# A change to a kernel

A Trainium2 kernel in Tile for eight cores. Each change is traced through the code before it is run; then its result is given, and at the end why.

## The inputs

From the reference program:

~~~python
D_MODEL = 1024
BATCH = 1
SEQ = 512
DEPTH = 1
N_HEADS = 8
HEAD_DIM = 64
ATTN_WIDTH = N_HEADS * HEAD_DIM
IDX_HEADS = 4
IDX_DIM = 64
TOPK_MAX = 256
Q_BLOCK = 128
POOL_WINDOWS = (2, 4, 8, 16)
POOL_GROUPS = 4
POOL_GROUP_DIM = 128
POOL_WIDTH = POOL_GROUPS * POOL_GROUP_DIM
D_FF = 2816
CONV_WIDTH = 3
EPS = 1e-6
N_MOD = 6
IN_SIZES = (ATTN_WIDTH, ATTN_WIDTH, ATTN_WIDTH,
            IDX_HEADS * IDX_DIM, IDX_DIM, IDX_HEADS,
            POOL_WIDTH,
            D_MODEL, D_MODEL)
IN_TOTAL = sum(IN_SIZES)
kernel_name = "hybrid_dsa_pool_convffn_block"
_drawn_inputs = setup_float32
def setup_float32(seed: int = 0) -> dict:
    key = jax.random.key(0)
    ks = jax.random.split(key, 20)
    f = jnp.float32
    D = D_MODEL
    nrm = lambda k, shape, fan: jax.random.normal(k, shape, f) * (fan ** -0.5)
    return {
        "x": jax.random.normal(ks[0], (BATCH, SEQ, D), f),
        "c": jax.random.normal(ks[1], (BATCH, D), f),
        "w_ada": nrm(ks[2], (DEPTH, D, N_MOD * D), D) * 0.5,
        "b_ada": jax.random.normal(ks[3], (DEPTH, N_MOD * D), f) * 0.02,
        "norm1_g": 1.0 + 0.05 * jax.random.normal(ks[4], (DEPTH, D), f),
        "w_in": nrm(ks[5], (DEPTH, D, IN_TOTAL), D),
        "q_norm_g": 1.0 + 0.05 * jax.random.normal(ks[6], (DEPTH, HEAD_DIM), f),
        "k_norm_g": 1.0 + 0.05 * jax.random.normal(ks[7], (DEPTH, HEAD_DIM), f),
        "w_attn_br": nrm(ks[8], (DEPTH, ATTN_WIDTH, D), ATTN_WIDTH),
        "w_pool_grp": nrm(ks[9], (DEPTH, POOL_GROUPS, POOL_GROUP_DIM, POOL_GROUP_DIM), POOL_GROUP_DIM),
        "pool_scale": 1.0 + 0.1 * jax.random.normal(ks[10], (DEPTH, POOL_WIDTH), f),
        "w_pool_br": nrm(ks[11], (DEPTH, POOL_WIDTH, D), POOL_WIDTH),
        "w_out": nrm(ks[12], (DEPTH, D, D), D),
        "norm2_g": 1.0 + 0.05 * jax.random.normal(ks[13], (DEPTH, D), f),
        "w_up": nrm(ks[14], (DEPTH, D, 2 * D_FF), D),
        "conv_w": nrm(ks[15], (DEPTH, CONV_WIDTH, 2 * D_FF), CONV_WIDTH),
        "conv_b": jax.random.normal(ks[16], (DEPTH, 2 * D_FF), f) * 0.02,
        "w_down": nrm(ks[17], (DEPTH, D_FF, D), D_FF),
    }
def setup_float32(seed=0):
    import zlib
    import numpy as np
    out = dict(_drawn_inputs(seed))
    spreads = {}
    factors = {'norm1_g': 3.005,
     'q_norm_g': 8.0,
     'k_norm_g': 8.0,
     'pool_scale': 3.569,
     'norm2_g': 3.736,
     'conv_b': 8.0}
    for name, (base, spread) in spreads.items():
        noise = np.random.default_rng([zlib.crc32(name.encode()), seed]).standard_normal(out[name].shape)
        drawn = base * np.exp(spread * noise) if base else spread * noise
        out[name] = __import__('jax').numpy.asarray(drawn.astype(out[name].dtype))
    for name, factor in factors.items():
        out[name] = (out[name] * factor).astype(out[name].dtype)
    return out
def setup_inputs():
    return {k: jnp.asarray(v).astype(jnp.bfloat16) for k, v in setup_float32(0).items()}
~~~

## The kernel

This version passes the check below. Parts that the changes do not touch are left out, as marked.

~~~python
import ml_dtypes
import numpy as np
import concourse.bass as bass
import concourse.tile as tile
from concourse import mybir
BF = mybir.dt.bfloat16
F32 = mybir.dt.float32
I16 = mybir.dt.int16
I32 = mybir.dt.int32
A = mybir.AluOpType
AF = mybir.ActivationFunctionType
X = mybir.AxisListType.X
ALL = ("core_a", "core_b", "hbm")
NEG = -1e30
MASKED = -1e37
TAKEN = -(2.0**126)
HUGE = 3e38
STEPS = (343.0, 49.0, 7.0, 1.0)
SPAN = 2401.0
EPS = 1e-6
def input_shard_spec():
    return {
        "x": (None, ALL, None),
        "c": (None, ALL),
        "w_ada": (None, ALL, None),
        "w_attn_br": (None, None, ALL),
        "w_pool_br": (None, None, ALL),
    }
def _constants():
    eye = np.eye(128, dtype=np.float32)
    p = np.arange(128)
    ident = np.concatenate([eye, eye[:, :64] + eye[:, 64:]], 1)
    negi = np.where(eye[:, :64] + eye[:, 64:] > 0, NEG, 0.0)
    base = np.concatenate([ident, negi], 1)
    eye2 = ident[:, 128:192]
    later = np.concatenate([p[:, None] <= p[None, :], np.ones((128, 384))], 1)
    search = np.concatenate([np.tile(eye2, (1, 2)), -1024 * eye2, TAKEN * eye2, later], 1)
    sel = np.zeros((8, 128, 32), np.float32)
    for r in range(8):
        top = p < 64
        many = 64 * r + p % 64 >= 128
        sel[r, :, 0] = np.where(top, -1e-37, 1e-37)
        sel[r, :, 1] = many
        sel[r, :, 2] = np.where(many, TAKEN / 2, HUGE)
        sel[r, :, 3] = 1
        j = [np.where(top, 1, 2), np.where(top, 3, 4), np.where(top, 5, 6)]
        for c in range(3):
            sel[r, :, 4 + c] = j[c] * STEPS[0] + 0.5 - 2
            sel[r, :, 8 + c] = 256 if c == 2 else 384
            for i in range(3):
                sel[r, :, 12 + 4 * i + c] = j[c] * (STEPS[i + 1] - STEPS[i])
        sel[r, :, 7] = 1 - 2
        sel[r, :, 24:32] = np.arange(8)
    band = np.zeros((8, 128, 272), np.float32)
    for r in range(8):
        w = 2 << (r // 2)
        s, t = p[:, None], p[None, :]
        inside = (t >= s) & (t - s < w)
        band[r, :, 0:128] = inside / np.minimum(t + 1, w) - eye
        band[r, :, 128:256] = inside / w - eye
        e = np.arange(16)[None, :]
        band[r, :, 256:272] = (e + 128 - s < w) / w
    key = np.arange(512)
    causal = np.zeros((8, 64, 1024), np.float32)
    for r in range(8):
        late = key[None, :] > (64 * r + np.arange(64))[:, None]
# ... lines 67 to 74 left out
    return (
        base.astype(bf), band.astype(bf), causal.astype(bf), aug.astype(bf),
        np.tile(eye2, (1, 2)).astype(np.float32), search.astype(bf), sel,
    )
def kernel(tc: tile.TileContext, ins: dict, outs: list) -> None:
    nc = tc.nc
    V, S, T, P = nc.vector, nc.scalar, nc.tensor, nc.gpsimd
# ... lines 82 to 85 left out
    with tc.sbuf_pool(name="sb", bufs=1) as sb, tc.psum_pool(name="ps", bufs=1) as pp, tc.manual_schedule():
        def sbt(shape, dt, name, tag=None):
            return sb.tile(shape, dt, name=name, tag=tag or name)
        def bank(i, name, shape=(128, 512), dt=F32):
            return pp.tile(list(shape), dt, name=name, tag=f"bank{i}")
        def load(dst, src):
            nc.sync.dma_start(out=dst, in_=src)
        zero = sbt([128, 512], BF, "zero")
# ... lines 94 to 97 left out
        ct = sbt([128, 1], BF, "ct")
        load(ct[:], ins["c"].rearrange("o p -> p o"))
        wa = sbt([128, 6144], BF, "wa")
        wad = ins["w_ada"][0]
        load(wa[:, 0:2048], wad[:, 0:2048])
        xo = sbt([64, 1024], BF, "xo")
        S.dma_start(out=xo[:], in_=ins["x"][0])
        cb = sbt([128, 256], BF, "cb")
        load(cb[:], base_d[:, :])
        ident, i2, negi = cb[:, 0:128], cb[:, 128:192], cb[:, 192:256]
        veca = sbt([56, 128], BF, "veca")
        def rows(name):
            return ins[name].rearrange("o (k p) -> (o k) p", p=128)
        S.dma_start(out=veca[0:8, :], in_=rows("norm1_g"))
        S.dma_start(out=veca[8:56, :], in_=rows("b_ada"))
        w_in = ins["w_in"][0].rearrange("(k p) n -> p k n", p=128)
        widx = sbt([128, 8, 324], BF, "widx")
        load(widx[:], w_in[:, :, 1536:1860])
        pid = nc.sync.partition_id()
        causal = sbt([64, 1024], BF, "causal")
        load(causal[:], causal_d[bass.ds(pid, 1), :, :].rearrange("o p f -> (o p) f"))
        i2f = sbt([128, 128], F32, "i2f")
        load(i2f[:], i2f_d[:, :])
        wq = sbt([128, 8, 256], BF, "wq")
        gqk = sbt([64, 2], BF, "gqk")
# ... lines 123 to 125 left out
        csr = sbt([128, 768], BF, "csr")
        i2b, cntz, takz, later = csr[:, 0:128], csr[0:64, 128:192], csr[0:64, 192:256], csr[:, 256:768]
        csl = sbt([128, 32], F32, "csl")
        wg = sbt([128, 8, 256], BF, "wg")
# ... lines 130 to 135 left out
        wup = sbt([128, 8, 704], BF, "wup")
        wout = sbt([128, 8, 1024], BF, "wout")
        w_down = ins["w_down"][0].rearrange("(r q) n -> q r n", r=8)
        wd = [sbt([128, 8, 1024], BF, f"wd{j}") for j in range(2)]
        def gate(dst):
            P.memset(dst, 0.0)
        def load_heads():
            for i, off in enumerate((0, 512, 1024, 1860)):
                load(wq[:, :, 64 * i : 64 * i + 64], w_in[:, :, bass.ds(pid * 64 + off, 64)])
            load(csr[:], search_d[:, :])
            load(csl[:], sel_d[bass.ds(pid, 1), :, :].rearrange("o p f -> (o p) f"))
            load(gqk[:, 0:1], ins["q_norm_g"].rearrange("o p -> p o"))
            load(gqk[:, 1:2], ins["k_norm_g"].rearrange("o p -> p o"))
            aug = aug_d[bass.ds(pid, 1), :, :].rearrange("o p f -> (o p) f")
            load(qT[64:66, :], aug[:, 0:512])
            load(kT[64:66, :], aug[:, 512:1024])
            load(band[:], band_d[bass.ds(pid, 1), :, :].rearrange("o p f -> (o p) f"))
        def load_branches():
            load(vecb[0:8, :], rows("norm2_g"))
            load(vecb[8:12, :], rows("pool_scale"))
            load(cvv[0:2, :], ins["conv_b"].rearrange("o (h n) -> (o h) n", h=2)[:, bass.ds(pid * 352, 352)])
            cwd = ins["conv_w"][0].rearrange("j (h n) -> j h n", h=2)
            for j in range(3):
                load(cvv[2 + 2 * j : 4 + 2 * j, :], cwd[j, :, bass.ds(pid * 352, 352)])
            for i, off in enumerate((2372, 3396)):
                load(wg[:, :, 128 * i : 128 * i + 128], w_in[:, :, bass.ds(pid * 128 + off, 128)])
            load(wgrp[:], ins["w_pool_grp"][0].rearrange("g c d -> c g d"))
            load(wpb[:], ins["w_pool_br"][0].rearrange("(g d) n -> d g n", d=128))
            load(wa[:, 2048:6144], wad[:, 2048:6144])
            for h in range(2):
                load(wbr[64 * h : 64 * h + 64, :, :], ins["w_attn_br"][0].rearrange("(r d) n -> d r n", d=64))
            for h in range(2):
                load(xh[64 * h : 64 * h + 64, :], ins["x"][0, :, 512 * h : 512 * h + 512])
            w_up = ins["w_up"][0].rearrange("(k p) n -> p k n", p=128)
            for h in range(2):
                load(wup[:, :, 352 * h : 352 * h + 352], w_up[:, :, bass.ds(pid * 352 + 2816 * h, 352)])
            load(wout[:], ins["w_out"][0].rearrange("(k p) n -> p k n", p=128))
        def load_down(j, parts):
            n = 128 if j < 2 else 96
            for c in parts:
                load(wd[j][0:n, 2 * c : 2 * c + 2, :], w_down[128 * j : 128 * j + n, 2 * c : 2 * c + 2, :])
        mg1 = sbt([128, 8, 16], F32, "mg1")
        mg2 = sbt([128, 8, 32], F32, "mg2")
        hT = sbt([128, 8, 8, 64], BF, "hT")
        kiT = sbt([128, 8, 2, 64], BF, "kiT")
        pooled = sbt([64, 8, 512], BF, "pooled")
        mk = sbt([64, 8, 512], BF, "mk")
        oall = sbt([128, 8, 256], BF, "oall")
        mT = sbt([128, 8, 64], BF, "mT")
        h2T = [sbt([128, 8, 256], BF, f"h2T{i}") for i in range(2)]
        actA = [sbt([128, 8, 64], BF, f"actA{j}") for j in range(3)]
        fall = [sbt([128, 8, 256], BF, f"fall{j}") for j in range(2)]
        shared = [mg1, mg2, hT, kiT, pooled, mk, oall, mT, *h2T, *actA, *fall]
        G = [list(range(8))]
        with tc.collective(replica_groups=G, shared_outs=[t[:] for t in shared], sems=17) as cc:
            sems = list(cc.sems)
            warm_count = [0]
            def warm(b, n):
                warm_count[0] += 1
                t = bank(b, f"warm{warm_count[0]}")
                for _ in range(n):
                    T.matmul(t[:], lhsT=zero[:, 0:128], rhs=zero[:], start=True, stop=True)
            def send(dst, src, pattern="R p f -> S p R f"):
                s = sems.pop(0)
                return dst, s, cc.remote_dma_broadcast_einops(dst, src, remote_sem=s, repeat=pattern)
            def send_all(dst, src):
                s = sems.pop(0)
                return dst, s, cc.remote_dma_broadcast_einops(dst, src, remote_sem=s, rearrange="R p S f -> S p R f")
            def recv(handle):
                dst, s, inc = handle
                cc.wait_inc(s, inc, acquire=[dst])
# ... lines 207 to 212 left out
            def mod_partials(ps, first, n):
                for t in range(n):
                    for h in range(2):
                        T.matmul(
                            ps[:, t : t + 1], lhsT=wa[:, 128 * (first + t) : 128 * (first + t) + 128],
                            rhs=scp[:, h : h + 1], start=h == 0, stop=h == 1,
                        )
# ... lines 220 to 222 left out
            V.tensor_copy(mp1[:], psm[:])
            x_mg1 = send(mg1[:], mp1[:])
            gate(wq[0:1, 0, 0:1])
            load_heads()
            qb = sbt([128, 2, 2, 128], BF, "qb")
            P.memset(qb[:], 0.0)
            junk = sbt([128, 1024], BF, "junk")
            ss = sbt([64, 1], F32, "ss")
            S.activation(junk[0:64, :], xo[:], AF.Square, accum_out=ss[:])
            mhalf = sbt([128, 8], F32, "mhalf")
            V.memset(mhalf[:], -0.5)
            ms = sbt([64, 1], F32, "ms")
            V.tensor_scalar(out=ms[:], in0=ss[:], scalar1=1.0 / 1024, scalar2=EPS, op0=A.mult, op1=A.add)
            rstd = sbt([64, 1], F32, "rstd")
            P.tensor_tensor(out=rstd[:], in0=ms[:], in1=mhalf[0:64, 0:1], op=A.pow)
            recv(x_mg1)
            i2w = sbt([128, 4, 128], F32, "i2w")
            for i, step in enumerate(STEPS):
                P.tensor_scalar(out=i2w[:, i, :], in0=i2f[:], scalar1=step, scalar2=0.0, op0=A.mult, op1=A.add)
            dg = sbt([64, 2, 64], BF, "dg")
            V.tensor_scalar(out=dg[:, 0, :], in0=ident[0:64, 0:64], scalar1=rstd[:], scalar2=None, op0=A.mult)
            V.scalar_tensor_tensor(
                out=dg[:, 1, :], in0=ident[0:64, 0:64], scalar=rstd[:], in1=dg[:, 0, :], op0=A.mult, op1=A.subtract
            )
            psv = bank(2, "psv", (128, 56), BF)
            T.transpose(psv[:], veca[:], ident[0:56, 0:56])
            vt = sbt([128, 56], F32, "vt")
            S.copy(vt[:], psv[:])
            psx = bank(1, "psx")
            for k in range(8):
                for h in range(2):
# ... lines 254 to 286 left out
            def rows_of(src, k):
                return src[k // 4][:, 64 * (k % 4) : 64 * (k % 4) + 64]
# ... lines 289 to 291 left out
            def index_keys(which):
                for n in which:
                    src, k = parts[n]
                    for g in range(2):
                        T.matmul(
                            psk[64 * g : 64 * g + 64, :], lhsT=widx[:, k, 256:320], rhs=rows_of(src, k),
                            start=n == 0, stop=n == 15,
                        )
# ... lines 300 to 320 left out
            V.tensor_tensor(out=kp[:, 1, :], in0=psk[:], in1=kp[:, 0, :], op=A.subtract)
            x_ki = send(kiT[:].rearrange("p r h t -> p r (h t)"), kp[:].rearrange("p h t -> p (h t)"))
            x_h = [
                send(hT[:, 4 * i : 4 * i + 4, :, :], hhi[i][:].rearrange("p (k t) -> p k t", k=4), "R p k t -> S p k R t")
                for i in range(2)
            ]
            warm(7, 8)
            for g in range(2):
                rs = slice(64 * g, 64 * g + 64)
                for m in range(2):
                    S.copy(qb[rs, 0, m, rs], psi[m][rs, :])
                    V.tensor_tensor(out=qb[rs, 1, m, rs], in0=psi[m][rs, :], in1=qb[rs, 0, m, rs], op=A.subtract)
            wp = sbt([128, 2], F32, "wp")
            for g in range(2):
                rs = slice(64 * g, 64 * g + 64)
                V.tensor_copy(wp[rs, :], psw[rs, :].rearrange("p (j g) -> p j g", g=2)[:, :, g])
            recv(x_ki)
            for x in x_h:
                recv(x)
            gate(vecb[0:1, 0:1])
            load_branches()
            psl = [bank((5, 1)[j], f"psl{j}") for j in range(2)]
            for j in range(2):
                for n, (qh, kh) in enumerate(((0, 0), (1, 0), (0, 1))):
                    T.matmul(psl[j][:], lhsT=qb[:, qh, j, :], rhs=kiT[:, :, kh, :], start=n == 0, stop=n == 2)
            s0 = sbt([128, 512], F32, "s0")
            r1 = sbt([128, 512], F32, "r1")
            V.tensor_scalar(out=s0[:], in0=psl[0][:], scalar1=0.0, scalar2=wp[:, 0:1], op0=A.max, op1=A.mult)
            S.activation(r1[:], psl[1][:], AF.Relu)
            V.scalar_tensor_tensor(out=s0[:], in0=r1[:], scalar=wp[:, 1:2], in1=s0[:], op0=A.mult, op1=A.add)
            psq = {}
            ssq = sbt([128, 4, 2], F32, "ssq")
            vu = sbt([128, 4, 128], BF, "vu")
            qk = sbt([128, 4, 128], BF, "qk")
            def project(i):
                if i % 2 == 0:
                    psq[i // 2] = bank((0, 1)[i // 2], f"psq{i // 2}")
                p, o = psq[i // 2], 256 * (i % 2)
                for k in range(8):
                    T.matmul(
                        p[:, o : o + 256], lhsT=hT[:, k, 2 * i : 2 * i + 2, :].rearrange("p r t -> p (r t)"),
                        rhs=wq[:, k, :], start=k == 0, stop=k == 7,
                    )
            def squares(i):
                p, o = psq[i // 2], 256 * (i % 2)
                for j in range(2):
                    S.activation(
                        junk[:, 0:64], p[:, o + 64 * j : o + 64 * j + 64], AF.Square, accum_out=ssq[:, i, j : j + 1]
                    )
            def values(j):
                S.copy(
                    vu[:, 2 * j : 2 * j + 2, :], psq[j][:].rearrange("p (i c) -> p i c", i=2)[:, :, 128:256]
                )
            rq = sbt([128, 8], F32, "rq")
            rq2 = sbt([128, 8], F32, "rq2")
            def root():
                P.tensor_scalar(
                    out=rq[:], in0=ssq[:].rearrange("p i j -> p (i j)"), scalar1=1.0 / 64, scalar2=EPS,
                    op0=A.mult, op1=A.add,
                )
                P.tensor_tensor(out=rq2[:], in0=rq[:], in1=mhalf[:], op=A.pow)
            plo = sbt([64, 512], BF, "plo")
            x_pool = []
            def pool():
                psp = bank(3, "psp", (64, 512))
                for i in range(4):
                    T.matmul(
                        psp[:, 128 * i : 128 * i + 128], lhsT=vu[:, i, 64:128],
                        rhs=band[:, 0:128] if i == 0 else band[:, 128:256], start=True, stop=i == 0,
                    )
                    if i:
                        T.matmul(
                            psp[:, 128 * i : 128 * i + 16], lhsT=vu[:, i - 1, 64:128], rhs=band[:, 256:272],
                            start=False, stop=True,
                        )
                S.copy(plo[:], psp[:])
                x_pool.append(send(pooled[:], plo[:]))
            gq32 = sbt([64, 2], F32, "gq32")
            S.activation(gq32[:, 0:1], gqk[:, 0:1], AF.Copy, scale=0.125)
            S.copy(gq32[:, 1:2], gqk[:, 1:2])
            pst = []
            def normalise(i):
                p = psq[i // 2]
                for j in range(2):
                    o = 256 * (i % 2) + 64 * j
                    S.activation(
                        qk[:, i, 64 * j : 64 * j + 64], p[:, o : o + 64], AF.Copy,
                        scale=rq2[:, 2 * i + j : 2 * i + j + 1],
                    )
                if not pst:
                    pst.append(bank(3, "pst", (64, 2, 512), BF))
                for j in range(2):
                    T.transpose(pst[0][:, j, 128 * i : 128 * i + 128], qk[:, i, 64 * j : 64 * j + 64], ident)
            def heads(j):
                S.activation((qT, kT)[j][0:64, :], pst[0][:, j, :], AF.Copy, scale=gq32[:, j : j + 1])
            vt2 = sbt([128, 12], F32, "vt2")
            vt3 = sbt([128, 3, 8], F32, "vt3")
            def vectors():
                psv2 = bank(3, "psv2", (128, 12), BF)
                T.transpose(psv2[:], vecb[:], ident[0:12, 0:12])
                S.copy(vt2[:], psv2[:])
                psv3 = bank(3, "psv3", (128, 3, 8), BF)
                for j in range(3):
                    n = 128 if j < 2 else 96
                    T.transpose(psv3[0:n, j, :], cvv[:, 128 * j : 128 * j + n], ident[0:8, 0:8])
                for j in range(3):
                    n = 128 if j < 2 else 96
                    S.copy(vt3[0:n, j, :], psv3[0:n, j, :])
            tg = sbt([128, 2, 512], F32, "tg")
            psg = {}
            def gates(j, half):
                if half == 0:
                    psg[j] = bank(7, f"psg{j}")
                for k in range(4 * half, 4 * half + 4):
                    T.matmul(
                        psg[j][:], lhsT=wg[:, k, 128 * j : 128 * j + 128], rhs=hT[:, k, :, :],
                        start=k == 0, stop=k == 7,
                    )
                if half:
                    S.activation(tg[:, j, :], psg[j][:], AF.Tanh, scale=0.5)
            wgT = sbt([128, 4, 128], BF, "wgT")
            wps = sbt([128, 4, 128], BF, "wps")
            def groups():
                psgt = bank(3, "psgt", (128, 4, 128), BF)
                for g in range(4):
                    T.transpose(psgt[:, g, :], wgrp[:, g, :], ident)
                S.copy(wgT[:], psgt[:])
                for g in range(4):
                    P.tensor_scalar(
                        out=wps[:, g, :], in0=wpb[:, g, :], scalar1=vt2[:, 8 + g : 9 + g], scalar2=0.0,
                        op0=A.mult, op1=A.add,
                    )
            weff = sbt([64, 8, 128], BF, "weff")
            def pool_weights(b):
                pse = bank(3, f"pse{b}", (64, 4, 128))
                for r in range(4):
                    g, h = (4 * b + r) // 2, r % 2
                    T.matmul(
                        pse[:, r, :], lhsT=wgT[:, g, 64 * h : 64 * h + 64], rhs=wps[:, g, :], start=True, stop=True
                    )
                S.copy(weff[:, 4 * b : 4 * b + 4, :], pse[:])
            psm2 = []
            mp2 = sbt([128, 32], F32, "mp2")
            def rest_of_mod(q):
                if not psm2:
                    psm2.append(bank(3, "psm2", (128, 32)))
                mod_partials(psm2[0][:, 8 * q : 8 * q + 8], 16 + 8 * q, 8)
                if q == 3:
                    S.copy(mp2[:], psm2[0][:])
            project(0)
            am = sbt([128, 1], F32, "am")
            V.tensor_reduce(out=am[:], in_=s0[:], op=A.max, axis=X, apply_absolute_value=True)
            pss = bank(6, "pss")
            T.matmul(pss[:], lhsT=i2b[0:64, :], rhs=causal[:, 0:512], start=True, stop=False)
            T.matmul(pss[:], lhsT=i2f[:], rhs=s0[:], start=False, stop=True)
            pn = bank(2, "pn", (128, 8))
            T.matmul(pn[:, 0:1], lhsT=i2f[:], rhs=am[:], start=True, stop=True)
            squares(0)
            project(1)
            sbf = sbt([128, 512], BF, "sbf", tag="x1b")
            S.copy(sbf[:], pss[:])
            scr = sbt([128, 4, 512], BF, "scr", tag="grow")
            ja, jb, z, zsel = scr[:, 0, :], scr[:, 1, :], scr[0:64, 2, :], scr[0:64, 3, :]
            sg = sbt([128, 1], F32, "sg")
            S.activation(ja[:], pss[:], AF.Sign, bias=csl[:, 0:1], accum_out=sg[:])
            bound = sbt([128, 1], BF, "bound")
            V.tensor_copy(bound[:], pn[:, 0:1])
            kb = sbt([128, 1], F32, "kb")
            V.tensor_copy(kb[:], bound[:].bitcast(I16))
            p1 = sbt([128, 1], F32, "p1")
            V.tensor_scalar(out=p1[:], in0=kb[:], scalar1=2.0, scalar2=3.0 - SPAN, op0=A.mult, op1=A.add)
            p2 = sbt([128, 4], F32, "p2")
            V.tensor_scalar(out=p2[:], in0=csl[:, 4:8], scalar1=kb[:], scalar2=None, op0=A.subtract)
            flip = sbt([128, 512], I16, "flip", tag="mg")
            key = sbt([128, 512], I16, "key", tag="h2")
            V.tensor_scalar(
                out=flip[:], in0=sbf[:].bitcast(I16), scalar1=0.0, scalar2=32767.0, op0=A.is_lt, op1=A.mult
            )
            V.tensor_tensor(out=key[:], in0=flip[:], in1=sbf[:].bitcast(I16), op=A.bitwise_xor)
            e0 = sbt([128, 1], F32, "e0")
            V.tensor_scalar(out=e0[:], in0=sg[:], scalar1=-256.0, scalar2=None, op0=A.is_ge)
            T.matmul(pn[:, 1:2], lhsT=i2f[:], rhs=e0[:], start=True, stop=True)
            V.tensor_scalar(out=z[:], in0=key[0:64, :], scalar1=0.0, scalar2=None, op0=A.is_equal)
            t4 = [sbt([128, 4], F32, f"t4{i}") for i in range(4)]
            ep = sbt([128, 1], F32, "ep")
            V.tensor_scalar(out=ep[:], in0=pn[:, 1:2], scalar1=1.5, scalar2=p1[:], op0=A.is_ge, op1=A.mult)
            V.tensor_scalar(out=t4[0][:], in0=p2[:], scalar1=ep[:], scalar2=None, op0=A.add)
            nz = sbt([64, 2], F32, "nz")
            rz = sbt([64, 1], F32, "rz")
            zT = sbt([128, 4, 64], BF, "zT")
            zs = sbt([64, 512], BF, "zs", tag="finb2")
            work0 = sbt([64, 512], F32, "work0", tag="x1")
            work1 = sbt([64, 512], F32, "work1", tag="r1")
            psz, psr = [], []
            def zeros1():
                psz.append(bank(4, "psz", (128, 4, 64), BF))
                for j in range(4):
                    T.transpose(psz[0][:, j, :], z[:, 128 * j : 128 * j + 128], ident[0:64, 0:64])
                S.copy(zT[:], psz[0][:])
            def zeros2():
                psr.append(bank(5, "psr", (64, 512)))
                for j in range(4):
                    T.matmul(
                        psr[0][:, 128 * j : 512], lhsT=zT[:, j, :], rhs=later[:, 0 : 512 - 128 * j],
                        start=j == 0, stop=False,
                    )
                T.matmul(psr[0][:], lhsT=cntz, rhs=z[:], start=False, stop=True)
            def zeros3():
                S.activation(zs[:], psr[0][:], AF.Sign, bias=rz[:], scale=-1.0)
                S.activation(zsel[:], zs[:], AF.Relu, scale=-TAKEN)
                P.tensor_tensor(out=work1[:], in0=work0[:], in1=zsel[:], op=A.subtract)
            gaps = [
                [lambda: squares(1), lambda: values(0), zeros1, lambda: project(2)],
                [lambda: squares(2), zeros2, lambda: project(3)],
                [lambda: squares(3), lambda: values(1), root, lambda: gates(0, 0)],
                [zeros3, pool, lambda: gates(0, 1)],
            ]
            for i in range(4):
                acc = sbt([128, 3], F32, f"acc{i}")
                ind = sbt([128, 3], F32, f"ind{i}")
                S.activation(ja[:], key[:], AF.Sign, bias=t4[i][:, 2:3], scale=-1.0, accum_out=acc[:, 2:3])
                for c in range(2):
                    V.tensor_scalar(
                        out=jb[:], in0=key[:], scalar1=t4[i][:, c : c + 1], scalar2=None, op0=A.is_le, op1=A.add,
                        accum_out=acc[:, c : c + 1],
                    )
                if i == 0:
                    V.tensor_scalar(
                        out=nz[:, 0:1], in0=pn[0:64, 1:2], scalar1=1.0, scalar2=csl[0:64, 1:2],
                        op0=A.not_equal, op1=A.mult,
                    )
                    V.tensor_scalar(out=nz[:, 1:2], in0=nz[:, 0:1], scalar1=-1.0, scalar2=None, op0=A.mult)
                    V.tensor_scalar(
                        out=rz[:], in0=sg[0:64, :], scalar1=-0.5, scalar2=-128.0 - 1023.5, op0=A.mult, op1=A.add
                    )
                if i < 3:
                    pre = sbt([128, 4], F32, f"pre{i}")
                    V.tensor_tensor(out=pre[:], in0=t4[i][:], in1=csl[:, 12 + 4 * i : 16 + 4 * i], op=A.add)
                V.tensor_tensor(out=ind[:], in0=acc[:], in1=csl[:, 8:11], op=A.is_le)
                if i == 0:
                    S.copy(work0[:], pss[0:64, :])
                for step in gaps[i]:
                    step()
                for c in range(3):
                    T.matmul(
                        pn[:, 2 + i : 3 + i], lhsT=i2w[:, i, :], rhs=ind[:, c : c + 1], start=c == 0, stop=c == 2
                    )
                if i < 3:
                    V.tensor_tensor(
                        out=t4[i + 1][:], in0=pre[:], in1=pn[:, 2 + i : 3 + i].to_broadcast([128, 4]), op=A.add
                    )
            hi = sbt([64, 1], F32, "hi")
            V.scalar_tensor_tensor(
                out=hi[:], in0=pn[0:64, 5:6], scalar=t4[3][0:64, 3:4], in1=nz[:, 0:1], op0=A.add, op1=A.mult
            )
            above = sbt([64, 512], BF, "above", tag="finb")
            ch = sbt([64, 1], F32, "ch")
            V.tensor_scalar(
                out=above[:], in0=key[0:64, :], scalar1=hi[:], scalar2=None, op0=A.is_gt, op1=A.add, accum_out=ch[:]
            )
            work = sbt([64, 512], F32, "work")
            V.scalar_tensor_tensor(
                out=work[:], in0=above[:], scalar=TAKEN, in1=work1[:], op0=A.mult, op1=A.add
            )
            more = sbt([64, 4], F32, "more")
            V.tensor_scalar(
# ... lines 587 to 597 left out
            V.match_replace(work[:], m8[:], work[:], TAKEN)
            T.matmul(pn[0:1, 6:7], lhsT=more[:, 2:3], rhs=csl[0:64, 3:4], start=True, stop=True)
            flag = sbt([1, 1], I32, "flag")
            S.copy(flag[:], pn[0:1, 6:7])
            wide = nc.values_load(flag[:], engines=[mybir.EngineType.DVE], min_val=0, max_val=64)
            with tc.If(wide > 0):
                for i in range(16):
                    src = work0 if i == 0 else work
                    V.max(m8[:], src[:])
                    V.match_replace(work[:], m8[:], src[:], TAKEN)
            mask = sbt([64, 512], BF, "mask")
            V.scalar_tensor_tensor(
                out=mask[:], in0=work[:], scalar=csl[0:64, 2:3], in1=causal[:, 512:1024], op0=A.is_gt, op1=A.max
            )
            x_mk = send(mk[:], mask[:])
            for i in range(4):
                normalise(i)
            for j in range(2):
                heads(j)
            vectors()
            groups()
            for half in range(2):
                gates(1, half)
            S.activation(tiny[:], tiny[:], AF.Exp)
            pssc = [bank(b, f"pssc{i}") for i, b in enumerate((4, 5, 0, 1))]
            for i in range(4):
                w = 128 * (i + 1)
                T.matmul(pssc[i][:, 0:w], lhsT=qT[:, 128 * i : 128 * i + 128], rhs=kT[:, 0:w], start=True, stop=False)
            recv(x_mk)
            gate(wd[0][0:1, 0, 0:1])
            load_down(0, range(4))
            for i in (3, 2, 1, 0):
                w = 128 * (i + 1)
                for h in range(2):
                    T.matmul(
                        pssc[i][64 * h : 64 * h + 64, 0:w], lhsT=negi[0:64, :], rhs=mk[:, 2 * i + h, 0:w],
                        start=False, stop=True,
                    )
            warm(3, 3)
            pexp = sbt([128, 4, 512], BF, "pexp")
            nmax = sbt([128, 4], F32, "nmax")
            rsum = sbt([128, 4], F32, "rsum")
            rinv = sbt([128, 4], F32, "rinv")
            dgr = sbt([128, 4, 128], BF, "dgr")
            pT = sbt([128, 4, 4, 128], BF, "pT")
            pso = bank(2, "pso", (128, 256))
            ob = sbt([128, 256], BF, "ob")
            for i in (3, 2, 1, 0):
                w = 128 * (i + 1)
                V.tensor_reduce(out=nmax[:, i : i + 1], in_=pssc[i][:, 0:w], op=A.max, axis=X, negate=True)
                S.activation(
                    pexp[:, i, 0:w], pssc[i][:, 0:w], AF.Exp, bias=nmax[:, i : i + 1],
# ... lines 650 to 652 left out
            for i in (3, 2, 1, 0):
# ... lines 654 to 656 left out
                for j in range(i + 1):
                    T.matmul(
                        pspt[:, j, :], lhsT=pexp[:, i, 128 * j : 128 * j + 128], rhs=dgr[:, i, :], start=True, stop=True
                    )
                if i % 2:
                    V.tensor_copy(pT[:, i, 0 : i + 1, :], pspt[:, 0 : i + 1, :])
                else:
                    S.copy(pT[:, i, 0 : i + 1, :], pspt[:, 0 : i + 1, :])
                rs = slice(64 * (i // 2), 64 * (i // 2) + 64)
                for j in range(i + 1):
                    T.matmul(
                        pso[rs, 128 * (i % 2) : 128 * (i % 2) + 128],
                        lhsT=vu[:, j, 0:64], rhs=pT[:, i, j, :], start=j == 0, stop=j == i,
                    )
                if i % 2 == 0:
                    if i:
                        S.copy(ob[rs, :], pso[rs, :])
                    else:
                        V.tensor_copy(ob[rs, :], pso[rs, :])
                    x_o.append(send(oall[rs], ob[rs, :]))
            S.activation(tiny[:], tiny[:], AF.Silu)
            for q in range(4):
                rest_of_mod(q)
            x_mg2 = send(mg2[:], mp2[:])
            for b in range(2):
                pool_weights(b)
            recv(x_pool[0])
            psyp = bank(7, "psyp")
            for r in range(8):
                T.matmul(psyp[:], lhsT=weff[:, r, :], rhs=pooled[:, r, :], start=r == 0, stop=r == 7)
            yp = sbt([128, 512], F32, "yp")
            V.scalar_tensor_tensor(out=yp[:], in0=tg[:, 1, :], scalar=1.0, in1=psyp[:], op0=A.add, op1=A.mult)
            recv(x_mg2)
            mod2 = sbt([128, 32], F32, "mod2")
            V.tensor_reduce(out=mod2[:], in_=mg2[:].rearrange("p r t -> p t r"), op=A.add, axis=X)
            V.tensor_tensor(out=mod2[:], in0=mod2[:], in1=vt[:, 24:56], op=A.add)
            b2 = mod2[:, 8:16]
            a2 = sbt([128, 8], F32, "a2")
            V.scalar_tensor_tensor(
                out=a2[:], in0=mod2[:, 16:24], scalar=1.0, in1=vt2[:, 0:8], op0=A.add, op1=A.mult
# ... lines 697 to 701 left out
            def gate_rows(j):
                psgr = bank((3, 7)[j], f"psgr{j}")
                for h in range(2):
                    for k in range(4):
                        T.matmul(
                            psgr[64 * h : 64 * h + 64, 128 * k : 128 * k + 128],
                            lhsT=gb[:, j, 4 * h + k : 4 * h + k + 1].to_broadcast([128, 64]),
                            rhs=ident, start=True, stop=True,
                        )
                S.copy(grow[:, j, :], psgr[:])
# ... lines 712 to 719 left out
                for r in range(8):
                    T.matmul(
                        psy[:], lhsT=wbr[64 * h : 64 * h + 64, r, :], rhs=oall[64 * h : 64 * h + 64, r, :],
                        start=r == 0, stop=r == 7,
                    )
                cs = slice(256 * h, 256 * h + 256)
                V.scalar_tensor_tensor(
                    out=mt[:, cs], in0=tg[:, 0, cs], scalar=1.0, in1=psy[:], op0=A.add, op1=A.mult
                )
                V.tensor_tensor(out=mg[:, cs], in0=mt[:, cs], in1=yp[:, cs], op=A.add)
            x_m = send_all(mT[:], mg[:].rearrange("p (s t) -> p s t", s=8))
            warm(6, 6)
            recv(x_m)
            gate(wd[1][0:1, 0, 0:1])
            load_down(1, range(3))
            pso2 = bank(0, "pso2")
            for k in range(8):
                for h in range(2):
                    T.matmul(
                        pso2[64 * h : 64 * h + 64, :], lhsT=mT[:, k, :], rhs=wout[:, k, 512 * h : 512 * h + 512],
                        start=k == 0, stop=k == 7,
                    )
            warm(6, 6)
            x1 = sbt([128, 512], F32, "x1")
            x1b = sbt([128, 512], BF, "x1b")
            xg = sbt([128, 512], F32, "xg", tag="s0")
            ss2 = sbt([128, 2], F32, "ss2")
            for c in range(2):
                cs = slice(256 * c, 256 * c + 256)
# ... lines 749 to 752 left out
            for c in range(2):
                T.matmul(pss2[:], lhsT=i2f[:], rhs=ss2[:, c : c + 1], start=c == 0, stop=c == 1)
            ms2 = sbt([128, 1], F32, "ms2")
            V.tensor_scalar(out=ms2[:], in0=pss2[:], scalar1=1.0 / 1024, scalar2=EPS, op0=A.mult, op1=A.add)
# ... lines 757 to 763 left out
            for h in range(2):
                psh = bank((2, 3)[h], f"psh{h}", (128, 4, 64))
                for k in range(4):
                    T.matmul(
                        psh[:, k, :], lhsT=x1b[64 * h : 64 * h + 64, 128 * k : 128 * k + 128],
                        rhs=dg2[64 * h : 64 * h + 64, :], start=True, stop=True,
                    )
                for k in range(4):
                    kk = 4 * h + k
                    if k % 2:
                        V.tensor_scalar(
                            out=h2[:, kk, :], in0=psh[:, k, :], scalar1=a2[:, kk : kk + 1],
                            scalar2=b2[:, kk : kk + 1], op0=A.mult, op1=A.add,
                        )
                    else:
                        S.activation(
                            h2[:, kk, :], psh[:, k, :], AF.Identity, scale=a2[:, kk : kk + 1],
                            bias=b2[:, kk : kk + 1],
                        )
                x_h2.append(send(h2T[h][:], h2[:, 4 * h : 4 * h + 4, :].rearrange("p k t -> p (k t)")))
            for x in x_h2:
                recv(x)
            wd.append(sbt([128, 8, 1024], BF, "wd2", tag="wout"))
            gate(wd[1][0:1, 6, 0:1])
            load_down(1, range(3, 4))
            load_down(2, range(4))
            P.tensor_tensor(out=x1[:], in0=xg[:], in1=xh[:], op=A.add)
            warm(2, 10)
            psu = {}
            order = [(j, h) for j in range(3) for h in range(2)]
            for b, jh in zip((0, 4, 5, 6, 7, 1), order):
                psu[jh] = bank(b, f"psu{jh[0]}{jh[1]}")
            def up(jh, half):
                j, h = jh
                n = 128 if j < 2 else 96
                c0 = 352 * h + 128 * j
                for k in range(4):
                    kk = 4 * half + k
                    T.matmul(
                        psu[jh][0:n, :], lhsT=wup[:, kk, c0 : c0 + n], rhs=h2T[half][:, :, 64 * k : 64 * k + 64],
                        start=kk == 0, stop=kk == 7,
                    )
# ... lines 806 to 828 left out
            def down(j):
                n = 128 if j < 2 else 96
                for r in range(8):
                    for h in range(2):
                        T.matmul(
                            psd[64 * h : 64 * h + 64, :], lhsT=actA[j][0:n, r, :],
                            rhs=wd[j][0:n, r, 512 * h : 512 * h + 512],
                            start=(j == 0 and r == 0), stop=(j == 2 and r == 7),
                        )
# ... lines 838 to 847 left out
            for c in range(2):
                cs = slice(256 * c, 256 * c + 256)
                V.tensor_tensor(out=fin[:, cs], in0=grow[:, 1, cs], in1=psd[:, cs], op=A.mult)
                V.tensor_tensor(out=finb[:, c, :], in0=fin[:, cs], in1=x1[:, cs], op=A.add)
                x_f.append(send(fall[c][:], finb[:, c, :]))
            od = out[0].rearrange("(r t) (h c f) -> h c t r f", t=64, h=2, c=2)
            for c in range(2):
# ... lines 855 to 858 left out
~~~

## The check

Each version is built for the chip and then run in the instruction-level simulator with its race detector on. The run must end, and the outputs must be finite and agree with the reference within bounds. A version can fail by a data race, a semaphore race, a deadlock, NaN or inf, wrong values, a read of memory that it has not written, or a refusal by the build. The simulator fills memory that was never written with NaN and refuses most reads of bytes that still belong to an earlier tile. Tile gives a tile its slot at its first write; tiles of one tag take their slots in the order in which the code first writes them, while other ready work may be reordered; a deadlock over slots is found when the kernel is built.

## Change 1, to the kernel above

~~~diff
--- before.py
+++ after.py
@@ -15,8 +15,8 @@
 MASKED = -1e37
 TAKEN = -(2.0**126)
 HUGE = 3e38
-STEPS = (343.0, 49.0, 7.0, 1.0)
-SPAN = 2401.0
+STEPS = (336.0, 48.0, 7.0, 1.0)
+SPAN = 2352.0
 EPS = 1e-6
 def input_shard_spec():
     return {
@@ -45,11 +45,11 @@
         sel[r, :, 3] = 1
         j = [np.where(top, 1, 2), np.where(top, 3, 4), np.where(top, 5, 6)]
         for c in range(3):
-            sel[r, :, 4 + c] = j[c] * STEPS[0] + 0.5 - 2
+            sel[r, :, 4 + c] = j[c] * STEPS[0] + 0.5 - 4
             sel[r, :, 8 + c] = 256 if c == 2 else 384
             for i in range(3):
                 sel[r, :, 12 + 4 * i + c] = j[c] * (STEPS[i + 1] - STEPS[i])
-        sel[r, :, 7] = 1 - 2
+        sel[r, :, 7] = 1 - 4
         sel[r, :, 24:32] = np.arange(8)
     band = np.zeros((8, 128, 272), np.float32)
     for r in range(8):
@@ -169,7 +169,6 @@
             w_up = ins["w_up"][0].rearrange("(k p) n -> p k n", p=128)
             for h in range(2):
                 load(wup[:, :, 352 * h : 352 * h + 352], w_up[:, :, bass.ds(pid * 352 + 2816 * h, 352)])
-            load(wout[:], ins["w_out"][0].rearrange("(k p) n -> p k n", p=128))
         def load_down(j, parts):
             n = 128 if j < 2 else 96
             for c in parts:
@@ -236,7 +235,7 @@
             rstd = sbt([64, 1], F32, "rstd")
             P.tensor_tensor(out=rstd[:], in0=ms[:], in1=mhalf[0:64, 0:1], op=A.pow)
             recv(x_mg1)
-            i2w = sbt([128, 4, 128], F32, "i2w")
+            i2w = sbt([128, 4, 128], BF, "i2w")
             for i, step in enumerate(STEPS):
                 P.tensor_scalar(out=i2w[:, i, :], in0=i2f[:], scalar1=step, scalar2=0.0, op0=A.mult, op1=A.add)
             dg = sbt([64, 2, 64], BF, "dg")
@@ -339,6 +338,7 @@
                 recv(x)
             gate(vecb[0:1, 0:1])
             load_branches()
+            load_down(0, range(4))
             psl = [bank((5, 1)[j], f"psl{j}") for j in range(2)]
             for j in range(2):
                 for n, (qh, kh) in enumerate(((0, 0), (1, 0), (0, 1))):
@@ -352,11 +352,11 @@
             ssq = sbt([128, 4, 2], F32, "ssq")
             vu = sbt([128, 4, 128], BF, "vu")
             qk = sbt([128, 4, 128], BF, "qk")
-            def project(i):
-                if i % 2 == 0:
+            def project(i, half):
+                if i % 2 == 0 and half == 0:
                     psq[i // 2] = bank((0, 1)[i // 2], f"psq{i // 2}")
                 p, o = psq[i // 2], 256 * (i % 2)
-                for k in range(8):
+                for k in range(4 * half, 4 * half + 4):
                     T.matmul(
                         p[:, o : o + 256], lhsT=hT[:, k, 2 * i : 2 * i + 2, :].rearrange("p r t -> p (r t)"),
                         rhs=wq[:, k, :], start=k == 0, stop=k == 7,
@@ -467,28 +467,32 @@
                 mod_partials(psm2[0][:, 8 * q : 8 * q + 8], 16 + 8 * q, 8)
                 if q == 3:
                     S.copy(mp2[:], psm2[0][:])
-            project(0)
-            am = sbt([128, 1], F32, "am")
+            for half in range(2):
+                project(0, half)
+            am = sbt([128, 1], BF, "am")
             V.tensor_reduce(out=am[:], in_=s0[:], op=A.max, axis=X, apply_absolute_value=True)
             pss = bank(6, "pss")
             T.matmul(pss[:], lhsT=i2b[0:64, :], rhs=causal[:, 0:512], start=True, stop=False)
             T.matmul(pss[:], lhsT=i2f[:], rhs=s0[:], start=False, stop=True)
             pn = bank(2, "pn", (128, 8))
-            T.matmul(pn[:, 0:1], lhsT=i2f[:], rhs=am[:], start=True, stop=True)
+            T.matmul(pn[:, 0:1], lhsT=i2b, rhs=am[:], start=True, stop=True)
             squares(0)
-            project(1)
+            for half in range(2):
+                project(1, half)
+            project(2, 0)
             sbf = sbt([128, 512], BF, "sbf", tag="x1b")
             S.copy(sbf[:], pss[:])
             scr = sbt([128, 4, 512], BF, "scr", tag="grow")
             ja, jb, z, zsel = scr[:, 0, :], scr[:, 1, :], scr[0:64, 2, :], scr[0:64, 3, :]
             sg = sbt([128, 1], F32, "sg")
             S.activation(ja[:], pss[:], AF.Sign, bias=csl[:, 0:1], accum_out=sg[:])
+            squares(1)
             bound = sbt([128, 1], BF, "bound")
             V.tensor_copy(bound[:], pn[:, 0:1])
             kb = sbt([128, 1], F32, "kb")
             V.tensor_copy(kb[:], bound[:].bitcast(I16))
             p1 = sbt([128, 1], F32, "p1")
-            V.tensor_scalar(out=p1[:], in0=kb[:], scalar1=2.0, scalar2=3.0 - SPAN, op0=A.mult, op1=A.add)
+            V.tensor_scalar(out=p1[:], in0=kb[:], scalar1=2.0, scalar2=7.0 - SPAN, op0=A.mult, op1=A.add)
             p2 = sbt([128, 4], F32, "p2")
             V.tensor_scalar(out=p2[:], in0=csl[:, 4:8], scalar1=kb[:], scalar2=None, op0=A.subtract)
             flip = sbt([128, 512], I16, "flip", tag="mg")
@@ -497,9 +501,9 @@
                 out=flip[:], in0=sbf[:].bitcast(I16), scalar1=0.0, scalar2=32767.0, op0=A.is_lt, op1=A.mult
             )
             V.tensor_tensor(out=key[:], in0=flip[:], in1=sbf[:].bitcast(I16), op=A.bitwise_xor)
-            e0 = sbt([128, 1], F32, "e0")
+            e0 = sbt([128, 1], BF, "e0")
             V.tensor_scalar(out=e0[:], in0=sg[:], scalar1=-256.0, scalar2=None, op0=A.is_ge)
-            T.matmul(pn[:, 1:2], lhsT=i2f[:], rhs=e0[:], start=True, stop=True)
+            T.matmul(pn[:, 1:2], lhsT=i2b, rhs=e0[:], start=True, stop=True)
             V.tensor_scalar(out=z[:], in0=key[0:64, :], scalar1=0.0, scalar2=None, op0=A.is_equal)
             t4 = [sbt([128, 4], F32, f"t4{i}") for i in range(4)]
             ep = sbt([128, 1], F32, "ep")
@@ -530,14 +534,14 @@
                 S.activation(zsel[:], zs[:], AF.Relu, scale=-TAKEN)
                 P.tensor_tensor(out=work1[:], in0=work0[:], in1=zsel[:], op=A.subtract)
             gaps = [
-                [lambda: squares(1), lambda: values(0), zeros1, lambda: project(2)],
-                [lambda: squares(2), zeros2, lambda: project(3)],
-                [lambda: squares(3), lambda: values(1), root, lambda: gates(0, 0)],
-                [zeros3, pool, lambda: gates(0, 1)],
+                [lambda: project(2, 1), lambda: project(3, 0), lambda: project(3, 1), lambda: squares(2)],
+                [zeros1, lambda: squares(3), lambda: values(0), root, zeros2],
+                [lambda: values(1), lambda: normalise(0), lambda: gates(0, 0)],
+                [zeros3, lambda: gates(0, 1)],
             ]
             for i in range(4):
                 acc = sbt([128, 3], F32, f"acc{i}")
-                ind = sbt([128, 3], F32, f"ind{i}")
+                ind = sbt([128, 3], BF, f"ind{i}")
                 S.activation(ja[:], key[:], AF.Sign, bias=t4[i][:, 2:3], scale=-1.0, accum_out=acc[:, 2:3])
                 for c in range(2):
                     V.tensor_scalar(
@@ -569,6 +573,11 @@
                     V.tensor_tensor(
                         out=t4[i + 1][:], in0=pre[:], in1=pn[:, 2 + i : 3 + i].to_broadcast([128, 4]), op=A.add
                     )
+            pool()
+            for i in (1, 2, 3):
+                normalise(i)
+            for half in range(2):
+                gates(1, half)
             hi = sbt([64, 1], F32, "hi")
             V.scalar_tensor_tensor(
                 out=hi[:], in0=pn[0:64, 5:6], scalar=t4[3][0:64, 3:4], in1=nz[:, 0:1], op0=A.add, op1=A.mult
@@ -610,22 +619,23 @@
                 out=mask[:], in0=work[:], scalar=csl[0:64, 2:3], in1=causal[:, 512:1024], op0=A.is_gt, op1=A.max
             )
             x_mk = send(mk[:], mask[:])
-            for i in range(4):
-                normalise(i)
+            gate(wout[0:1, 0, 0:1])
+            load(wout[:], ins["w_out"][0].rearrange("(k p) n -> p k n", p=128))
             for j in range(2):
                 heads(j)
             vectors()
             groups()
-            for half in range(2):
-                gates(1, half)
+            for q in range(4):
+                rest_of_mod(q)
+            x_mg2 = send(mg2[:], mp2[:])
             S.activation(tiny[:], tiny[:], AF.Exp)
             pssc = [bank(b, f"pssc{i}") for i, b in enumerate((4, 5, 0, 1))]
             for i in range(4):
                 w = 128 * (i + 1)
                 T.matmul(pssc[i][:, 0:w], lhsT=qT[:, 128 * i : 128 * i + 128], rhs=kT[:, 0:w], start=True, stop=False)
+            for b in range(2):
+                pool_weights(b)
             recv(x_mk)
-            gate(wd[0][0:1, 0, 0:1])
-            load_down(0, range(4))
             for i in (3, 2, 1, 0):
                 w = 128 * (i + 1)
                 for h in range(2):
@@ -675,11 +685,6 @@
                         V.tensor_copy(ob[rs, :], pso[rs, :])
                     x_o.append(send(oall[rs], ob[rs, :]))
             S.activation(tiny[:], tiny[:], AF.Silu)
-            for q in range(4):
-                rest_of_mod(q)
-            x_mg2 = send(mg2[:], mp2[:])
-            for b in range(2):
-                pool_weights(b)
             recv(x_pool[0])
             psyp = bank(7, "psyp")
             for r in range(8):
@@ -731,7 +736,7 @@
             warm(6, 6)
             recv(x_m)
             gate(wd[1][0:1, 0, 0:1])
-            load_down(1, range(3))
+            load_down(1, range(4))
             pso2 = bank(0, "pso2")
             for k in range(8):
                 for h in range(2):
@@ -784,8 +789,7 @@
             for x in x_h2:
                 recv(x)
             wd.append(sbt([128, 8, 1024], BF, "wd2", tag="wout"))
-            gate(wd[1][0:1, 6, 0:1])
-            load_down(1, range(3, 4))
+            gate(wd[2][0:1, 0, 0:1])
             load_down(2, range(4))
             P.tensor_tensor(out=x1[:], in0=xg[:], in1=xh[:], op=A.add)
             warm(2, 10)
~~~

### Trace

1. The diff, hunk by hunk.
 - `STEPS` becomes 336, 48, 7, 1 and `SPAN` 2352. The `sel` offsets go from -2 to -4 (columns 4-6 and 7).
 - The `wout` load leaves `load_branches`. It returns after `x_mk = send(...)`, behind a gate on `wout`.
 - `i2w`, `am`, `e0` and `ind` become BF. Two matmuls into `pn` (bank 2) take `lhsT=i2b`.
 - `load_down(0, range(4))` moves up behind `load_branches()`, and its gate on `wd[0]` goes.
 - `project` gains `half`; banks 0 and 1 are split into k 0-3 and 4-7. `project(2, 0)` and `squares(1)` move ahead of the search loop.
 - `p1` uses 7 - SPAN.
 - `gaps` is rearranged: `normalise(0)` enters trip 2, and `pool` leaves trip 3. After the loop come `pool()`, `normalise(1..3)` and `gates(1, ...)`. Banks 3 and 7.
 - `rest_of_mod`, `x_mg2` and `pool_weights` (bank 3) move ahead of `recv(x_mk)`.
 - `load_down(1, range(4))` runs at once. `wd2` (tag "wout") gets its own gate.

2. Search grid. Does every level cover the interval the previous level leaves? 7·336 = 2352 = SPAN. An interval of 336 is 7·48. An interval of 48 is covered by 7·7 = 49, and 7 is 7·1. The `pre` columns are built from `STEPS[i + 1] - STEPS[i]`, so they follow. Covered.

3. Offsets. With `ep` = 0 the lower end is -kb - 4. With `ep` = p1 it is kb + 7 - 2352 - 4 = kb + 3 - 2352, so the upper end is kb + 3; before, it was kb + 1. Column 7 shifts by the same 4 steps' origin, from 1 - 2 to 1 - 4, so `hi` keeps its alignment with the thresholds. The margin above kb grows by two bf16 steps. Rounding `am` to bf16 costs at most half a step per half, and the sum is rounded again in `bound`; the wider margin absorbs it. The window loses 49 codes out of 2401 at the far end, about 0.4 of a binade out of nearly 19. That narrows the reach toward zero only slightly.

4. Are the BF operands exact? 336 = 21·16, 48, 7 and 1 all fit eight significant bits. `ind` and `e0` hold 0 or 1. The products accumulate in fp32 PSUM. Both operands of each matmul are now bf16: `i2w` with `ind`, `i2b` with `am` and `e0`. `i2b` is `csr[:, 0:128]`, loaded in `load_heads` from `np.tile(eye2, (1, 2))`, the same matrix as `i2f`. The `tensor_reduce` into bf16 is a max, not a sum, so nothing is accumulated at low precision.

5. Split `project`. Could a `start` in one group break another group open in the same bank? The Trainium skill's PSUM page says a second `first_mm` in a bank and quadrant clears the first group's bits. In bank 0 the order is (0,0), (0,1), (1,0), (1,1). In bank 1 it is (2,0), then in trip 0 (2,1), (3,0), (3,1). Group 2 is complete before group 3 starts. Between (2,0) and (2,1) the TensorE writes go to `pn` in bank 2 (the `e0` matmul), not bank 1. `psq[1]` is created by `i == 2, half == 0`, and its predecessor `psl1` was last read by the `AF.Relu` activation into `r1`, written earlier. No clash.

6. Is `ssq` complete before `root`? `squares(0)` and `squares(1)` come before the loop, `squares(2)` in trip 0, `squares(3)` in trip 1 before `root`. `values(0)` and `values(1)` precede `pool()`. `rq2` exists before `normalise(0)` in trip 2. All written in time.

7. Bank 3 through the loop. `bank(i, ...)` takes `tag=f"bank{i}"` from a pool with `bufs=1`, so bank 3 has one slot.
 - Trip 0: `project(2,1)`, `project(3,0)`, `project(3,1)`, `squares(2)`; none touches bank 3.
 - Trip 1: `zeros1` uses bank 4, `zeros2` bank 5.
 - Trip 2: `normalise(0)` runs `if not pst: pst.append(bank(3, "pst", (64, 2, 512), BF))`, then `T.transpose(pst[0][:, j, 0:128], ...)`. The first write gives `pst` the slot of bank 3: 2·512·2 = 2048 bytes, the whole bank.
 - Trip 3: `zeros3` and `gates(0, 1)`; nothing there releases bank 3.

8. After the loop `pool()` runs `psp = bank(3, "psp", (64, 512))`, and its first matmul is the first write of `psp`. Can `psp` have the slot yet? It must wait until `pst` is released, after all of `pst`'s accessors. Those still to come in the code are the transposes of `normalise(1)`, `normalise(2)` and `normalise(3)`, directly after `pool()`, and `heads(0)` and `heads(1)`, which read `pst[0][:, j, :]` after `x_mk`.

9. Could those later accessors run first? The three `normalise` calls write `pst` with `T.transpose`, on TensorE, the engine that issues the `psp` matmuls. The kernel is under `tc.manual_schedule()`, and the Trainium skill's TensorE page has MATMULs kept in program order. So the first `psp` matmul stands ahead of the transposes in the one TensorE stream, yet waits for them and for the `heads` copies that depend on them. Nor can a reordering settle it without `psp` overtaking: bank 3 tiles are first written in code order, `pst` before `psp`, and the slot must be freed by accesses queued behind the waiter. Before the change `pool` stood in trip 3 and all `normalise` calls came after it, so `psp` was read by `S.copy(plo[:], psp[:])` before `pst` began. Moving only `normalise(0)` ahead of `pool` closes the loop: `psp` waits for `pst`, and `pst` waits for instructions behind `psp`.

10. Remaining places. After `heads` and up to `warm(3, 3)`, bank 3 is used by `psv2`, `psv3`, `psgt`, `psm2`, `pse0` and `pse1`, each read before the next is written: `S.copy(mp2[:], psm2[0][:])` precedes `pool_weights`. `psg1` in bank 7 follows the last read of `psg0`, the Tanh activation. `wps` and `wgT` come from `groups()`, before `pool_weights`.

11. Loads and sends. `wout` is gated and loaded before the `pso2` matmuls. `wd2` shares tag "wout", and its gate now writes `wd[2]`, so it waits for those matmuls' reads. `wd[0]` is a tile of its own with no earlier contents, so the missing gate exposes nothing. The number of `send` calls is unchanged against `sems=17`; `x_mg2` merely takes its semaphore earlier, the same on every core.

12. Weighing. The numeric changes hold up on the printed lines, and the split accumulation groups do not interleave. The single certain fault is the slot cycle on tag "bank3" between `pst` and `psp`; it holds on every schedule and needs no data to appear. The omitted lines do not alter `bank`, `normalise` or `pool`. The build is forecast to report a deadlock over that slot.

Verdict before the run: it deadlocks (chance of passing: 3 in 100).

### Result

The version deadlocked.

~~~text
concourse.bass_interp.DeadlockException: Deadlock detected!
Tile psp_641 (needed by I-642, InstMatmult from kernel.py::387) is waiting for a slot of tag 'bank3' of pool 'ps' (bufs=1); all of that tag's slots are held by pst_612.
If the tiles on a line above must be live at the same time, raise bufs= for their tag or give some of them another tag.
Core 0, ins I-643, InstMatmult from kernel.py::387 deadlocked waiting for instruction I-642, InstMatmult from kernel.py::387 to start in instruction I-643
Core 0, ins I-644, InstMatmult from kernel.py::392 deadlocked waiting for instruction I-643, InstMatmult from kernel.py::387 to start in instruction I-644
Core 0, ins I-644, InstMatmult from kernel.py::392 deadlocked waiting for instruction I-642, InstMatmult from kernel.py::387 to start in instruction I-644
Core 0, ins I-645, InstMatmult from kernel.py::387 deadlocked waiting for instruction I-643, InstMatmult from kernel.py::387 to start in instruction I-645
Core 0, ins I-645, InstMatmult from kernel.py::387 deadlocked waiting for instruction I-644, InstMatmult from kernel.py::392 to start in instruction I-645
Core 0, ins I-646, InstMatmult from kernel.py::392 deadlocked waiting for instruction I-644, InstMatmult from kernels/tile_own_c
~~~

## Trying a fix

Steps 8 and 9 found it: the message's psp_641, needed by I-642 (line 387, the first matmul of `pool`), waits for 'bank3', held by pst_612. The later lines only queue behind I-642, and the last is cut. `psp` needs a bank free by then; bank 4 has only the finished `psz`.

~~~diff
--- before.py
+++ after.py
@@ -383,5 +383,5 @@
             x_pool = []
             def pool():
-                psp = bank(3, "psp", (64, 512))
+                psp = bank(4, "psp", (64, 512))
                 for i in range(4):
                     T.matmul(
~~~

On bank 4 `psp` waits only for the copy of `psz` into `zT` in trip 1, and `pssc0` waits for the copy into `plo`; both copies precede their waiters. `psp` fills one bank, so space holds. `pst` keeps bank 3 until `heads`. What remains is a fault hidden by the build stop: the narrower search window, or a left-out line using bank 4. Neither looks likely. Chance of passing: 85 in 100.

The patched version passed the check.

The run confirms that, with `psp` on bank 4, the whole change builds and passes; it was not run on a chip. The patch cures the fault and keeps `normalise(0)` in trip 2 and `pool()` after the loop. It gives up only a little freedom: the first write of `pssc0` now also waits for the copy into `plo`. No other printed place needs the same mend. No hunk was tested alone.

## Why change 1 failed

A tile's slot frees only after its last accessor, so on a one-slot tag every access to the first tile must be able to finish before the second tile's first write. In the passing kernel `pool` ran in trip 3 and every `normalise` came later, so `S.copy(plo[:], psp[:])` ended `psp` before `pst` began.

On a chip. The build stops while the instructions are being ordered, so no program exists and nothing reaches a chip.

The trace in hindsight. The forecast was right, and steps 7 to 9 decided it.

Step 3 is false twice. "The window loses 49 codes out of 2401 at the far end": the span shrinks by 49, but the window also shifts by 2. With `ep` = p1 the lower end goes from kb - 2400 to kb - 2349, so the far end loses 51; with `ep` = 0 the upper end goes from -kb + 2399 to -kb + 2348, again 51. "Column 7 shifts by the same 4 steps' origin": from 1 - 2 to 1 - 4 is a shift of 2, the same as columns 4 to 6.

Its view that the lost reach matters little was a guess about the data. The patched version keeps that grid and passes, which settles it for the check's inputs, and with it the bf16 operands and the split `project`.

To carry over. When an edit changes which of two tiles of one single-slot tag is written first, list every access to the tile now written first and check that none is queued behind, or depends on, the other tile's first write.
